# A change to a kernel

A Trainium2 kernel in Tile for eight cores. Each change is traced through the code before it is run; then its result is given, and at the end why.

## The inputs

From the reference program:

~~~python
D_MODEL = 2048
BATCH = 1
SEQ = 256
DEPTH = 2
CHUNK = 64
Q_BLOCK = 128
N_A = DEPTH // 2
N_B = DEPTH - N_A
PLE_DIM = 256
RMS_EPS = 1e-6
NEG_INF = -1e30
SB_HEAD_DIM = 128
SB_HEADS = D_MODEL // SB_HEAD_DIM
SB_WIDTH = SB_HEADS * SB_HEAD_DIM
QK_NOPE_DIM = 128
QK_ROPE_DIM = 64
V_HEAD_DIM = 128
MLA_HEADS = D_MODEL // V_HEAD_DIM
Q_LORA_RANK = D_MODEL // 4
KV_LORA_RANK = D_MODEL // 4
MLA_WIDTH = MLA_HEADS * V_HEAD_DIM
QK_HEAD_DIM = QK_NOPE_DIM + QK_ROPE_DIM
ROPE_THETA = 10000.0
DEPTH_2 = 1
MIX_WIDTH = D_MODEL
ATTN_WIDTH = MIX_WIDTH // 2
CONV_WIDTH = MIX_WIDTH - ATTN_WIDTH
N_HEADS = 8
HEAD_DIM = ATTN_WIDTH // N_HEADS
QK_DIM = HEAD_DIM // 2
CONV_K = 3
D_FF = ((8 * D_MODEL + 3 * 256 - 1) // (3 * 256)) * 256
N_BUCKETS = 32
MAX_DISTANCE = 128
NORM_EPS = 1e-6
SUBLN_EPS = 1e-5
IN_COLS = 3 * ATTN_WIDTH + 3 * CONV_WIDTH
_drawn_inputs = setup_float32
def setup_float32(seed=0):
    out = dict(first_inputs(seed))
    for name, value in second_inputs(seed + 1).items():
        if name != "x":
            out[name + "_2"] = value
    return out
def setup_float32(seed=0):
    import zlib
    import numpy as np
    out = dict(_drawn_inputs(seed))
    spreads = {}
    factors = {'lambda_q2_2': 8.0,
     'lambda_k2_2': 8.0,
     'subln_gain_2': 31.068,
     'conv_norm_gain_2': 22.538,
     'norm_ffn_post_2': 2.675,
     'lambda_q1_2': 64.0,
     'lambda_k1_2': 8.0}
    for name, (base, spread) in spreads.items():
        noise = np.random.default_rng([zlib.crc32(name.encode()), seed]).standard_normal(out[name].shape)
        drawn = base * np.exp(spread * noise) if base else spread * noise
        out[name] = __import__('jax').numpy.asarray(drawn.astype(out[name].dtype))
    for name, factor in factors.items():
        out[name] = (out[name] * factor).astype(out[name].dtype)
    return out
def setup_inputs():
    return {k: jnp.asarray(v).astype(jnp.bfloat16) for k, v in setup_float32(0).items()}
~~~

## The kernel

This version passes the check below. Parts that the changes do not touch are left out, as marked.

~~~python
import math
import ml_dtypes
import numpy as np
import concourse.bass as bass
from concourse import mybir
BF = mybir.dt.bfloat16
F32 = mybir.dt.float32
ALU = mybir.AluOpType
ACT = mybir.ActivationFunctionType
AX = mybir.AxisListType
ALL8 = ("core_a", "core_b", "hbm")
GROUPS = [list(range(8))]
NEG = -1e30
D = 2048
T = 256
EPS = 1e-6
def input_shard_spec():
    c3 = (None, None, ALL8)
    return {
        "norm_post": (None, ALL8),
        "w_out_a": c3,
        "w_uq": c3,
        "w_out_b": c3,
        "w_uk": (None, ALL8),
        "w_uv": (None, ALL8),
        "w_ple_proj": c3,
# ... lines 27 to 36 left out
def bucket(n):
    if n < 16:
        return n
    v = 16 + int(math.log(n / 16.0) / math.log(8.0) * 16 + 1e-9)
    return min(v, 31)
def const_tables():
# ... lines 43 to 57 left out
    cos, sin = np.cos(ang), np.sin(ang)
    cf = np.concatenate([np.concatenate([cos] * 4, axis=0), np.concatenate([-sin, sin, -sin, sin], axis=0)], axis=1)
    sel = np.zeros((8, 2 * 128))
    sel[0:4, 0:128] = 1.0 / 512
# ... lines 62 to 64 left out
    pt[4:8, :, 1] = 1.0
    return ident.astype(bf), cb, oh.astype(bf), cf.astype(np.float32), sel.astype(bf), pt
class InOrder:
    def __init__(self, tc, engine):
        self.tc, self.engine = tc, engine
    def __getattr__(self, name):
        call = getattr(self.engine, name)
        def ordered(*args, **how):
            return self.tc.keep_in_program_order(call(*args, **how))
        return ordered
class PoolOrder:
    def __init__(self, tc):
        self.tc, self.last = tc, None
    def run(self, call, ins=lambda r: r):
        if self.last is None:
            r = call()
        else:
            with self.tc.issue_after(self.last.ins):
                r = call()
        self.last = ins(r)
        return r
    def tensor_tensor(self, *args):
        return self.run(lambda: self.tc.nc.gpsimd.tensor_tensor(*args))
class Exchange:
    def __init__(self, tc, outs, sems, pool):
        self.pool = pool
        self.ctx = tc.collective(replica_groups=GROUPS, shared_outs=outs, sems=sems)
        self.cc = self.ctx.__enter__()
        self.n = 0
    def send(self, dst, src, **how):
        sem = self.cc.sems[self.n]
        self.n += 1
        inc = self.pool.run(lambda: self.cc.remote_dma_broadcast_einops(dst, src, remote_sem=sem, **how), lambda _: self.cc.last_trigger)
        self.cc.wait_inc(sem, inc, acquire=[dst])
    def close(self):
        self.ctx.__exit__(None, None, None)
def kernel(tc, ins, outs):
    from contextlib import ExitStack
    with ExitStack() as es:
        body(tc, tc.nc, ins, outs, es)
HALF = "R p f -> S p R f"
ROW = "R p f -> S (R p) f"
def body(tc, nc, ins, outs, es):
    G, SY = nc.gpsimd, nc.sync
    V, S, PE = [InOrder(tc, e) for e in (nc.vector, nc.scalar, nc.tensor)]
    PO = PoolOrder(tc)
    def load(out, in_, **how):
        tc.keep_in_program_order(SY.dma_start(out=out, in_=in_, **how))
    cst = es.enter_context(tc.sbuf_pool(name="cst", bufs=1))
# ... lines 114 to 119 left out
    def ps(shape=(128, 256), dt=F32):
        return psp.tile(list(shape), dt, tag="ps", name="ps")
    def t1k(dt=F32, tag="t1k", bufs=8):
        return tmp.tile([128, 256], dt, tag=tag, name=tag, bufs=bufs)
    def b1k(tag, bufs=3):
        return t1k(BF, tag, bufs)
# ... lines 126 to 128 left out
    oh_d = nc.inline_tensor(oh_np, name="oh_tab")
    cf_d = nc.inline_tensor(cf_np, name="cf_tab")
    sel_d = nc.inline_tensor(sel_np, name="sel_tab")
    pt_d = nc.inline_tensor(pt_np, name="pt_tab")
    def vec(ap):
        return ap.rearrange("(c p) -> c p", p=128)
    def wview(ap):
        return ap.rearrange("(c p) n -> p c n", p=128)
    xr = wp.tile([128, 2, D], BF, tag="w", name="xr")
    xv = ins["x"][0].rearrange("(b p) n -> p b n", p=128)
    def load_x(eng, i):
        return eng.dma_start(out=xr[:, :, i * 512:(i + 1) * 512], in_=xv[:, :, i * 512:(i + 1) * 512])
    idt = cst.tile([128, 128], BF, name="idt")
    gra = cst.tile([16, 128], BF, name="gra")
# ... lines 143 to 150 left out
    pid = SY.partition_id()
    pid4 = SY.snap(pid % 4)
    low = SY.snap(1 - pid // 4)
    high = SY.snap(pid // 4)
    def wtile(name):
        return wp.tile([128, 16, 256], BF, tag="w", name=name)
    def load_cols(name, view, n=8, t=None, lo=0, hi=None):
        t = wtile(name) if t is None else t
        step = 16 // n
        for i in range(lo, n if hi is None else hi):
            load(out=t[:, i * step:(i + 1) * step, :], in_=view[:, i * step:(i + 1) * step, :])
        return t
    wia = wview(ins["w_in_a"][0])
    def load_a(name, o):
        return load_cols(name, wia[:, :, bass.ds(pid * 256 + o * D, 256)], 4)
    wk, wq = load_a("wk", 1), load_a("wq", 0)
    cb = cst.tile([128, 6, 128], BF, name="cb")
    cbv = cb_d[:, :].rearrange("p (k n) -> p k n", n=128)
    load(out=cb[:, 0:2], in_=cbv[:, 0:2])
    neg_u, mask_a, mask_b, anti, dup64, same32b = [cb[:, i, :] for i in range(6)]
    wg, wv = load_a("wg", 3), load_a("wv", 2)
    off = {}
    nrow = 0
    wz = cst.tile([128, 256], BF, name="wz")
    V.memset(wz[:], 0.0)
    gr = cst.tile([128, 128], BF, name="gr")
    V.memset(gr[:], 0.0)
    def rows(name, ap, n, eng=G):
        nonlocal nrow
        eng.dma_start(out=gr[nrow:nrow + n, :], in_=ap)
        off[name] = nrow
        nrow += n
# ... lines 183 to 189 left out
    rows("ffnpre", vec(ins["norm_ffn_pre_2"][0]), 16)
    rows("ffnown", vec(ins["norm_ffn_pre_2"][0])[bass.ds(pid * 2, 2), :], 2, SY)
    rows("kvnown", vec(ins["kv_norm"][:])[bass.ds(pid * 2, 2), :], 2, SY)
    rows("convw", ins["conv_w_2"][0], 3)
    rows("convg", vec(ins["conv_norm_gain_2"][0]), 1)
    rows("subln", vec(ins["subln_gain_2"][0]), 1)
    rows("qln", vec(ins["q_latent_norm"][0])[bass.ds(pid4, 1), :], 1, SY)
    rows("kvln", vec(ins["kv_latent_norm"][:])[bass.ds(pid4, 1), :], 1, SY)
    ptt = cst.tile([128, 2], F32, name="ptt")
    load(out=ptt[:], in_=pt_d[bass.ds(pid, 1), :, :].rearrange("o p k -> (o p) k"))
    sel = cst.tile([8, 256], BF, name="sel")
    G.dma_start(out=sel[:], in_=sel_d[:, :])
    selq, selkv = sel[:, 0:128], sel[:, 128:256]
    lamr = act.tile([128, 4, 64], BF, name="lamr")
    for i, nm in enumerate(("lambda_q1_2", "lambda_k1_2", "lambda_q2_2", "lambda_k2_2")):
        G.dma_start(out=lamr[:, i, :], in_=ins[nm][0].partition_broadcast(128))
    oh = act.tile([32, 384], BF, name="oh")
    G.dma_start(out=oh[:], in_=oh_d[:, :])
    rb = act.tile([32, 1], BF, name="rb")
    G.dma_start(out=rb[:], in_=ins["rel_bias_2"][:, :])
    xo = act.tile([128, 2, 256], BF, name="xo")
    load(out=xo[:], in_=ins["x"][0].rearrange("(b p) n -> p b n", p=128)[:, :, bass.ds(pid * 256, 256)])
    pr = act.tile([128, 2, 2, 256], BF, name="pr")
    load(out=pr[:], in_=ins["p"][:, 0].rearrange("d (b p) n -> p d b n", p=128))
    wpp = act.tile([128, 2, 2, 256], BF, name="wpp")
    load(out=wpp[:], in_=ins["w_ple_proj"][:, :, :].rearrange("d (c p) n -> p d c n", p=128))
    woa = load_cols("woa", wview(ins["w_out_a"][0]))
    wpg0 = load_cols("wpg0", wview(ins["w_ple_gate"][0]), 8, None, 0, 4)
    LNQ_A, LNQ_B, LNQ_2 = -0.5 * math.log(128.0), -0.5 * math.log(192.0), -0.5 * math.log(64.0)
    cs = cst.tile([128, 8], F32, name="cs")
    for i, val in enumerate((EPS, 1e-5, LNQ_A, LNQ_B, LNQ_2)):
        V.memset(cs[:, i:i + 1], val)
    ones = cst.tile([128, 128], BF, name="ones")
    V.memset(ones[:], 1.0)
    neg_1 = cst.tile([128, 128], BF, name="neg_1")
    V.memset(neg_1[:], -1.0)
    ones128 = cst.tile([128, 128], BF, name="ones128")
    V.memset(ones128[:], 1.0 / 128)
    sel2048 = cst.tile([8, 128], BF, name="sel2048")
    V.memset(sel2048[:], 1.0 / 2048)
    sel1024 = cst.tile([8, 128], BF, name="sel1024")
    V.memset(sel1024[:], 1.0 / 1024)
    identf = cst.tile([128, 128], F32, name="identf")
    V.tensor_copy(identf[:], ident)
    def rsqrt(dst, src, scale=1.0, eps=0, ln_scale=None, power=-0.5):
        t = tmp.tile(list(src.shape), F32, tag="ln%d" % src.shape[-1], name="ln", bufs=3)
        S.activation(t[:], src, ACT.Ln, bias=cs[0:src.shape[0], eps:eps + 1], scale=scale)
        bias = 0.0 if ln_scale is None else cs[0:src.shape[0], ln_scale:ln_scale + 1]
        S.activation(dst, t[:], ACT.Exp, scale=power, bias=bias)
        return t
    def rsqrt0(dst, src):
        t = tmp.tile(list(src.shape), F32, tag="ln%d" % src.shape[-1], name="ln", bufs=3)
        S.activation(t[:], src, ACT.Ln)
        S.activation(dst, t[:], ACT.Exp, scale=-0.5)
        return t
    EXP_LN, EXP_TANH = "natural_log_exp_and_others", "exp_and_others"
    def sigmoid(dst, src):
        t = t1k(F32, "sgm", 3)
        n = src.shape[0]
        S.activation(t[0:n, :], src, ACT.Exp, scale=-1.0)
        S.activation(t[0:n, :], t[0:n, :], ACT.Ln, bias=1.0)
        S.activation(dst, t[0:n, :], ACT.Exp, scale=-1.0)
    scr = cst.tile([128, 16], BF, name="scr")
    ngate = 0
    def gate(ap):
        nonlocal ngate
        load(out=scr[0:1, ngate:ngate + 1], in_=ap)
        ngate += 1
    wrm = psw.tile([128, 512], F32, name="wrm")
    def warm(n):
        for _ in range(n):
            PE.matmul(wrm[:, 0:256], lhsT=wz[:, 0:128], rhs=wz[:], start=True, stop=True)
    xT = agp.tile([128, 16, 256], BF, tag="ag", name="xT")
    xg = agp.tile([128, 16, 256], BF, tag="ag", name="xg")
    ssq8 = act.tile([128, 2, 4], F32, name="ssq8")
    ssq = act.tile([128, 2], F32, name="ssq")
    junk = agp.tile([128, 2, 512], BF, tag="ag", name="junk")
    gpre0 = cst.tile([128, 16], F32, name="gpre0")
    warm(11)
    def transpose_x(q):
        pt = ps((128, 4, 256), BF)
        for c in range(4):
            for b in range(2):
                PE.transpose(pt[:, c, b * 128:(b + 1) * 128], xr[:, b, (4 * q + c) * 128:(4 * q + c + 1) * 128], ident)
        return pt
    def take_x(q, pt):
        if q == 1:
            for c in range(4):
                S.activation(xg[:, 4 * q + c, :], pt[:, c, :], ACT.Identity, scale=gpre0[:, 4 * q + c:4 * q + c + 1])
        else:
            V.tensor_tensor(xg[:, 4 * q:4 * q + 4, :], pt[:], gpre0[:, 4 * q:4 * q + 4].unsqueeze(2).to_broadcast([128, 4, 256]), ALU.mult)
        for b in range(2):
            S.activation(junk[:, b, :], xr[:, b, q * 512:(q + 1) * 512], ACT.Square, accum_out=ssq8[:, b, q:q + 1])
    def k_part(q):
        for h in range(2):
            for c in range(4 * q, 4 * q + 4):
                PE.matmul(pks[h][:], lhsT=wk[:, c, h * 128:(h + 1) * 128], rhs=xg[:, c, :], start=c == 0, stop=c == 15)
# ... lines 287 to 299 left out
    rt_a = act.tile([128, 2], F32, name="rt_a")
    V.tensor_reduce(ssq[:], ssq8[:], AX.X, ALU.add)
    lnt_a = rsqrt(rt_a[:], ssq[:], 1.0 / D)
    rt_ab = act.tile([128, 2], BF, name="rt_ab")
# ... lines 304 to 306 left out
    def mm(p, lhsTs, rhss, start=True, stop=True):
        n = len(lhsTs)
        for i in range(n):
            PE.matmul(p, lhsT=lhsTs[i], rhs=rhss[i], start=start and i == 0, stop=stop and i == n - 1)
    def cols(w, m, n=128):
        return [w[:, c, m * 128:m * 128 + n] for c in range(16)]
# ... lines 313 to 318 left out
    r_a = act.tile([128, 256], F32, name="r_a", tag="rx", bufs=2)
    V.tensor_copy(r_a[:], prb[:])
    rq_a = act.tile([128, 256], F32, name="rq_a", tag="rx", bufs=2)
    V.tensor_scalar(rq_a[:], prb[:], 128.0 ** -0.5, None, ALU.mult)
    mm(pqs[1][:], cols(wq, 1), xgs)
    kT = act.tile([128, 2, 256], BF, name="kT", tag="bk")
    qT = act.tile([128, 2, 256], BF, name="qT", tag="bq")
# ... lines 326 to 329 left out
    r_ah = act.tile([128, 256], F32, name="r_ah", tag="rr", bufs=4)
    V.tensor_scalar(r_ah[:], r_a[:], 0.5, None, ALU.mult)
    zs, wts = [], []
    def z_scores(h):
# ... lines 334 to 338 left out
        na = tmp.tile([128, 384], F32, tag="na", name="na")
# ... lines 340 to 342 left out
        sp = tmp.tile([128, 384], BF, tag="sp", name="sp")
        V.scalar_tensor_tensor(sp[:], z[:], 0.0, na[:], ALU.max, ALU.add)
        zs.append((z, sp))
    def weights(h):
        z, sp = zs[h]
        PE.matmul(z[:, 0:256], lhsT=neg_u, rhs=sp[:, 0:256], start=False, stop=False, skip_group_check=True)
        PE.matmul(z[:, 128:256], lhsT=neg_1[:], rhs=sp[:, 256:384], start=False, stop=True, skip_group_check=True)
        PE.matmul(z[:, 256:384], lhsT=neg_u, rhs=sp[:, 256:384], start=False, stop=True, skip_group_check=True)
        wT = tmp.tile([128, 384], BF, tag="wT", name="wT")
        S.activation(wT[:], z[:], ACT.Exp)
        wts.append(wT)
    vA = act.tile([128, 2, 256], BF, name="vA", tag="bv")
    def v_a(b):
        p = ps()
        mm(p[:], [xg[:, c, b * 128:(b + 1) * 128] for c in range(16)], [wv[:, c, :] for c in range(16)])
        S.activation(vA[:, b, :], p[:], ACT.Identity, scale=rt_a[:, b:b + 1])
    gss = [t1k(), t1k()]
    sgs = [t1k(), t1k()]
    def silu_tanh(m, p):
        V.tensor_tensor(gss[m][:], p[:], r_ah[:], ALU.mult)
        S.activation(sgs[m][:], gss[m][:], ACT.Tanh)
    def silu_mult(m):
        V.scalar_tensor_tensor(sgs[m][:], sgs[m][:], 1.0, gss[m][:], ALU.add, ALU.mult)
    z_scores(0)
    pgs_ = [ps()]
    mm(pgs_[0][:], cols(wg, 0)[0:5], xgs[0:5], stop=False)
    z_scores(1)
    mm(pgs_[0][:], cols(wg, 0)[5:16], xgs[5:16], start=False)
    weights(0)
    S.preload_act_table_set(EXP_TANH)
    silu_tanh(0, pgs_[0])
    v_a(0)
    weights(1)
    v_a(1)
    PE.matmul(wrm[:, 256:384], lhsT=gr[:], rhs=ident, start=True, stop=True)
    gn = cst.tile([128, 128], F32, name="gn")
    V.tensor_copy(gn[:], wrm[:, 256:384])
    silu_mult(0)
    def gain(name, n=1, i=0):
        return gn[:, off[name] + i:off[name] + i + n]
    def pv_out(p, v, w, h0, n=128):
        PE.matmul(p[:, 0:256], lhsT=v[:, 0, h0:h0 + n], rhs=w[:, 0:256], start=True, stop=False, skip_group_check=True)
        PE.matmul(p[:, 128:256], lhsT=v[:, 1, h0:h0 + n], rhs=w[:, 256:384], start=False, stop=True, skip_group_check=True)
    def ag_tile(name):
        return agp.tile([128, 2, 8, 256], BF, tag="ag", name=name)
    def st_tile(name):
        return act.tile([8, 256], BF, name=name, tag="st", bufs=2)
    pxo = ps((128, 2, 256), BF)
    for m in range(2):
        for b in range(2):
            PE.transpose(pxo[:, m, b * 128:(b + 1) * 128], xo[:, b, m * 128:(m + 1) * 128], ident)
    x_own = act.tile([128, 2, 256], F32, name="x_own", tag="res", bufs=2)
    S.copy(x_own[:], pxo[:])
    def ple_transpose(d, copy=True):
        pT = act.tile([128, 2, 256], BF, name=f"pT{d}", tag="pT")
        pp = ps((128, 2, 256), BF)
        for c in range(2):
            for b in range(2):
                PE.transpose(pp[:, c, b * 128:(b + 1) * 128], pr[:, d, b, c * 128:(c + 1) * 128], ident)
        if copy:
            S.copy(pT[:], pp[:])
        return pT, pp
    oAll = ag_tile("oAll")
    ex = Exchange(tc, [oAll[:]], 2, PO)
    oA = act.tile([128, 2, 256], BF, name="oA", tag="bo")
    pgs_.append(ps())
    mm(pgs_[1][:], cols(wg, 1)[0:5], xgs[0:5], stop=False)
    pos = [ps(), ps()]
    for h in range(2):
        pv_out(pos[h], vA, wts[h], h * 128)
    mm(pgs_[1][:], cols(wg, 1)[5:16], xgs[5:16], start=False)
    pT0, pp0 = ple_transpose(0, False)
    V.tensor_tensor(oA[:, 0, :], pos[0][:], sgs[0][:], ALU.mult)
    ex.send(oAll[:, 0], oA[:, 0], repeat=HALF)
    silu_tanh(1, pgs_[1])
    V.tensor_tensor(gss[1][:], pos[1][:], gss[1][:], ALU.mult)
    V.scalar_tensor_tensor(oA[:, 1, :], sgs[1][:], 1.0, gss[1][:], ALU.add, ALU.mult)
    ex.send(oAll[:, 1], oA[:, 1], repeat=HALF)
    ex.close()
    S.copy(pT0[:], pp0[:])
    gate(oA[0:1, 1, 0:1])
    cf = cst.tile([128, 512], F32, name="cf")
    load(out=cf[:], in_=cf_d[:, :])
    wkr = act.tile([128, 2, 128], BF, name="wkr", tag="k2")
    load(out=wkr[:, :, 0:64], in_=wview(ins["w_dkv"][:, :])[:, bass.ds(pid * 2, 2), 512:576])
    load_cols("wpg0", wview(ins["w_ple_gate"][0]), 8, wpg0, 4)
    wc = wp.tile([128, 16, 128], BF, tag="w", name="wc")
    wcv = (wview(ins["w_in_b"][0]), wview(ins["w_dkv"][:, :]))
    def load_wc(k):
        for i in range(4):
            load(out=wc[:, 4 * i:4 * i + 4], in_=wcv[k][:, 4 * i:4 * i + 4, bass.ds(pid4 * 128, 128)], cond=(low, high)[k])
    load(out=cb[:, 2:6], in_=cbv[:, 2:6])
    gb = cst.tile([128, 6, 16], BF, name="gb")
    gC = cst.tile([128, 1], F32, name="gC")
    gmix = cst.tile([128, 2], F32, name="gmix")
    gsub = cst.tile([128, 1], F32, name="gsub")
    nlam = act.tile([128, 1], F32, name="nlam")
    def gain_constants():
        tg = tmp.tile([128, 16], F32, tag="tg", name="tg")
        V.tensor_scalar(tg[:], gain("pre1", 16), ptt[:, 0:1], None, ALU.mult)
        V.scalar_tensor_tensor(gb[:, 0], gain("kvn", 16), ptt[:, 1:2], tg[:], ALU.mult, ALU.add)
        for i, nm in enumerate(("kvn", "pre1", "mixpre", "ffnpre")):
            V.tensor_copy(gb[:, 1 + i], gain(nm, 16))
        V.tensor_scalar(gC[:], gain("qln"), ptt[:, 0:1], None, ALU.mult)
        V.scalar_tensor_tensor(gC[:], gain("kvln"), ptt[:, 1:2], gC[:], ALU.mult, ALU.add)
        V.tensor_tensor(gmix[:], gain("mixpost", 2), gain("ffnown", 2), ALU.mult)
        V.tensor_scalar(gsub[:], gain("subln"), 0.8, None, ALU.mult)
    dcw = cst.tile([128, 3, 128], BF, name="dcw")
    def lambda_constant():
        for k in range(3):
            V.tensor_scalar(dcw[:, k], ident, gain("convw", 1, k), None, ALU.mult)
        lam = act.tile([128, 2], F32, name="lam")
        lp = tmp.tile([128, 2, 64], F32, tag="lp", name="lp", bufs=1)
        V.tensor_tensor(lp[:], lamr[:, 0:4:2, :], lamr[:, 1:4:2, :], ALU.mult)
        V.tensor_reduce(lam[:], lp[:], AX.X, ALU.add)
        S.activation(lam[:], lam[:], ACT.Exp)
        V.tensor_tensor(nlam[:], lam[:, 1:2], lam[:, 0:1], ALU.subtract)
        V.tensor_scalar(nlam[:], nlam[:], -0.2, None, ALU.add)
    def scale_w(w, i, n, eng=V):
        eng.tensor_tensor(w, w, gb[:, i].unsqueeze(2).to_broadcast([128, 16, n]), ALU.mult)
    def chunks(allt, j):
        return [allt[:, j, rr, :] for rr in range(8)]
    def wcols(w, j, m, n=128):
        return [w[:, 2 * rr + j, m * 128:m * 128 + n] for rr in range(8)]
    def ple_proj(d, pT):
        hp = act.tile([128, 2, 256], F32, name=f"hpp{d}", tag="hpp", bufs=2)
        for m in range(2):
            p = ps()
            mm(p[:], [wpp[:, d, c, m * 128:(m + 1) * 128] for c in range(2)], [pT[:, c, :] for c in range(2)])
            S.activation(hp[:, m], p[:], ACT.Copy, scale=0.5)
        return hp
    def pre_gate(y, wpg, rhss, m):
        p = []
        def part(lo, hi, copy=True):
            if lo == 0:
                p.append(ps())
            mm(p[0][:], cols(wpg, m)[lo:hi], rhss[lo:hi], start=lo == 0, stop=hi == 16)
            if hi == 16 and copy:
                S.copy(y[:, m], p[0][:])
            return p[0]
        return part
    S.preload_act_table_set(EXP_LN)
    ypre = act.tile([128, 2, 256], F32, name="ypre0", tag="ypre")
    pre_a = [pre_gate(ypre, wpg0, xTs, m) for m in range(2)]
    pre_a[0](0, 8)
    hpp = ple_proj(0, pT0)
    gain_constants()
    def row_mm(sqs):
        p = ps((1, 256))
        for i, sq in enumerate(sqs):
            PE.matmul(p[:], lhsT=ones[:, 0:1], rhs=sq, start=i == 0, stop=i == len(sqs) - 1)
        return p
    def row_stat(sqs, name):
        p = row_mm(sqs)
        row = act.tile([1, 256], BF, name=name, tag="row", bufs=2)
        S.copy(row[:], p[:])
        return row
    def sum_bc(st, sel_):
        p = ps()
        PE.matmul(p[:], lhsT=sel_, rhs=st[:], start=True, stop=True)
        return p
    def rbc_of(st, sel_, name, ln_scale=None):
        p = sum_bc(st, sel_)
        r = act.tile([128, 256], F32, name=name, tag="rr", bufs=4)
        t = rsqrt(r[:], p[:], ln_scale=ln_scale)
        return r, t
    def rtok_of(st, sel_, name):
        p = ps((128, 2))
        for b in range(2):
            PE.matmul(p[:, b:b + 1], lhsT=st[:, b * 128:(b + 1) * 128], rhs=sel_[:, 0:1], start=True, stop=True)
        r = act.tile([128, 2], F32, name=name)
        rsqrt(r[:], p[:])
        return r
    def out_proj(oall, wo, post, tagname, fill):
        goAll = ag_tile(tagname + "go")
        st = st_tile(tagname + "st1")
        ex = Exchange(tc, [goAll[:], st[:]], 3, PO)
        p = [ps(), ps()]
        for m in range(2):
            mm(p[m][:], wcols(wo, 0, m), chunks(oall, 0), stop=False)
        go = act.tile([128, 2, 256], BF, name="go", tag="go")
        sqs = []
        for m in range(2):
            mm(p[m][:], wcols(wo, 1, m), chunks(oall, 1), start=False)
            sq = b1k("sq")
            V.tensor_scalar(go[:, m, :], p[m][:], gain(post, 1, m), None, ALU.mult)
            if m == 0:
                ex.send(goAll[:, m], go[:, m], repeat=HALF)
            S.activation(sq[:], p[m][:], ACT.Square)
            sqs.append(sq[:])
        fill(0)
        row = row_stat(sqs, tagname + "row1")
        ex.send(st[:], row[:], repeat=ROW)
        ex.send(goAll[:, 1], go[:, 1], repeat=HALF)
        ex.close()
        fill(1)
        return go, goAll, st, sqs[1]
    def gate_stage(go, goAll, st, wpg, ys, hp, x_in, tagname, fill, late=None, part=None):
        xAll = ag_tile(tagname + "xAll")
        st2 = st_tile(tagname + "st2")
        ex = Exchange(tc, [xAll[:], st2[:]] + ([part[1][:]] if part else []), 4 if part else 3, PO)
        py = [ps(), ps()]
        mm(py[0][:], wcols(wpg, 0, 0), chunks(goAll, 0), stop=False)
# ... lines 546 to 553 left out
        r = act.tile([128, 256], F32, name=tagname + "r1", tag="rr", bufs=4)
        rsqrt(r[:], psum[:])
        S.preload_act_table_set(EXP_TANH)
        xb = act.tile([128, 2, 256], BF, name=tagname + "xb", tag="xb")
        xn = act.tile([128, 2, 256], F32, name=tagname + "xn", tag="res", bufs=2)
        sqs = []
        x1 = [t1k(F32, "x1", 2) for _ in range(2)]
        for m in range(2):
            PO.tensor_tensor(x1[m][:], go[:, m], r[:], ALU.mult)
            PO.tensor_tensor(x1[m][:], x1[m][:], x_in[:, m], ALU.add)
        t, sig = [t1k(), t1k()], [t1k(), t1k()]
        def gate_in(m, step):
            if step == 0:
                V.tensor_tensor(t[m][:], py[m][:], r[:], ALU.mult)
            else:
                V.tensor_tensor(t[m][:], t[m][:], ys[m], ALU.add)
                S.activation(sig[m][:], t[m][:], ACT.Tanh, scale=0.5)
        def gate_out(m, step):
            if step == 0:
                V.scalar_tensor_tensor(t[m][:], sig[m][:], 1.0, hp[:, m], ALU.add, ALU.mult)
            else:
                V.tensor_tensor(xb[:, m], t[m][:], x1[m][:], ALU.add)
                ex.send(xAll[:, m], xb[:, m], repeat=HALF)
        gate_in(0, 0)
        gate_in(0, 1)
        gate_out(0, 0)
        gate_out(0, 1)
        gate_in(1, 0)
        gate_in(1, 1)
        fill(0)
        gate_out(1, 0)
        gate_out(1, 1)
        for m in range(2):
            sq = b1k("sq")
            S.activation(sq[:], xb[:, m], ACT.Square)
            sqs.append(sq[:])
        if part:
            scale_wc(0, V)
            scale_wc(1, PO)
            pp_ = ps()
            mm(pp_[:], [part[0][:, m, :] for m in range(2)], [xb[:, m] for m in range(2)])
        row = row_stat(sqs, tagname + "row2")
        ex.send(st2[:], row[:], repeat=ROW)
        if part:
            pb_ = b1k("kab", 1)
            V.tensor_copy(pb_[:], pp_[:])
            ex.send(part[1][:], pb_[:], repeat=HALF)
        ex.close()
        for m in range(2):
            V.tensor_tensor(xn[:, m], t[m][:], x1[m][:], ALU.add)
        fill(1)
        fill(2)
        return xn, xAll, st2, sqs[1]
    bm = act.tile([128, 256], BF, name="bm")
    rv = act.tile([1, 384], BF, name="rv")
    V.memset(rv[:, 256:384], NEG)
    rv_d = nc.dram_tensor("rv_scratch", [1, 384], BF)
    def rel_bias():
        pb = ps((1, 384))
        PE.matmul(pb[:], lhsT=rb[:], rhs=oh[:], start=True, stop=True)
        S.copy(rv[:, 0:256], pb[:, 0:256])
    def rel_bias_store():
        S.dma_start(out=rv_d[:, :], in_=rv[:])
    def rel_bias_back():
        row = rv_d[:, :]
        S.dma_start(out=bm[:], in_=bass.AP(row.tensor, row.offset, [[1, 128], [1, 256]]))
    def fill_a(part):
        if part == 0:
            pre_a[0](8, 11)
        else:
            pre_a[0](11, 16)
            pre_a[1](0, 5)
    def scale_wc(j, eng):
        w = wc[:].rearrange("p (r j) n -> p j r n", j=2)[:, j]
        eng.tensor_tensor(w, w, gb[:, 0].rearrange("p (r j) -> p j r", j=2)[:, j].unsqueeze(2).to_broadcast([128, 8, 128]), ALU.mult)
    hps = [hpp, None]
    go, goAll, st, row = out_proj(oAll, woa, "post0", "a", fill_a)
    gate(row[0:1, 0:1])
    load_wc(0)
    vgb = wview(ins["w_in_b"][0])[:, :, bass.ds(512 + pid * 256, 256)]
    wgb = wtile("wgb")
    krAll = wp.tile([128, 8, 256], BF, tag="w", name="krAll")
    wuq = act.tile([128, 4, 2, 192], BF, name="wuq", tag="wuq")
    for i in range(4):
        load(out=wuq[:, i], in_=ins["w_uq"][0][i * 128:(i + 1) * 128, :].rearrange("p (h n) -> p h n", h=2))
    load_cols("wgb", vgb, 4, wgb, 0, 2)
    load_wc(1)
    cos_t, sin_t = cf[:, 0:256], cf[:, 256:512]
    wqr = act.tile([128, 4, 2, 128], BF, name="wqr")
    wuk = act.tile([128, 4, 256], BF, name="wuk", tag="wuk")
    wuv = act.tile([128, 4, 256], BF, name="wuv", tag="wuv")
    wob = wtile("wob")
    wpg1 = wtile("wpg1")
    win2 = wview(ins["w_in_2"][0])
    w2 = [wtile(f"w2_{k}") for k in range(3)]
    def load2(blocks, lo=0, hi=4):
        for b in blocks:
            for i in range(lo, hi):
                load(out=w2[b // 2][:, 4 * i:4 * i + 4, (b % 2) * 128:(b % 2) * 128 + 128], in_=win2[:, 4 * i:4 * i + 4, bass.ds(pid * 128 + b * 1024, 128)])
    def scale2(b, eng=V, lo=0, n=16):
        w = w2[b // 2][:, lo:lo + n, (b % 2) * 128:(b % 2) * 128 + 128]
        eng.tensor_tensor(w, w, gb[:, 3, lo:lo + n].unsqueeze(2).to_broadcast([128, n, 128]), ALU.mult)
    ys_a = [ypre[:, 0], None]
    def late_a(part):
        if part == 0:
            pre_a[1](5, 10)
        else:
            ys_a[1] = pre_a[1](10, 16, False)[:]
            rope_weights()
    def rope_weights():
        V.tensor_tensor(wkr[:, :, 0:64], wkr[:, :, 0:64], gain("kvnown", 2).unsqueeze(2).to_broadcast([128, 2, 64]), ALU.mult)
        for i in range(2):
            V.tensor_copy(wkr[:, :, 64 + i * 32:96 + i * 32], wkr[:, :, (i ^ 1) * 32:(i ^ 1) * 32 + 32])
    def fill_ga(part):
        if part == 0:
            hps.extend(ple_transpose(1, False))
            warm(14)
        elif part == 1:
            S.copy(hps[2][:], hps[3][:])
    x2, x2All, st2, row2 = gate_stage(go, goAll, st, wpg0, ys_a, hpp, x_own, "a", fill_ga, late_a, (wkr, krAll))
    hpp1 = hps[1]
    gate(row2[0:1, 0:1])
    load(out=wuk[:], in_=wview(ins["w_uk"][:, :]))
    def load_late():
        load(out=wuv[:], in_=wview(ins["w_uv"][:, :]))
        load_cols("wgb", vgb, 4, wgb, 2)
    def load_w(t, src, n=8):
        step = 16 // n
        for i in range(n):
            load(out=t[:, i * step:(i + 1) * step, :], in_=wview(src)[:, i * step:(i + 1) * step, :])
    cAll = agp.tile([128, 8, 256], BF, tag="ag", name="cAll")
    st3 = st_tile("st3")
    ex = Exchange(tc, [cAll[:], st3[:]], 2, PO)
    pc = ps()
    mm(pc[:], [wc[:, 2 * rr, :] for rr in range(8)], chunks(x2All, 0), stop=False)
    hpp1 = ple_proj(1, hps[2])
    rel_bias()
    mm(pc[:], [wc[:, 2 * rr + 1, :] for rr in range(8)], chunks(x2All, 1), start=False)
    x2s = [x2All[:, c % 2, c // 2, :] for c in range(16)]
    ub = act.tile([128, 256], BF, name="ub")
    S.activation(ub[:], pc[:], ACT.Identity, scale=gC[:])
    ex.send(cAll[:], ub[:], repeat=HALF)
    usq = b1k("sq")
    S.activation(usq[:], pc[:], ACT.Square)
    S.preload_act_table_set(EXP_LN)
    def scale_gate(eng, lo, col):
        w = wgb[:, lo:lo + 8, col:col + 128]
        eng.tensor_tensor(w, w, gb[:, 2, lo:lo + 8].unsqueeze(2).to_broadcast([128, 8, 128]), ALU.mult)
    scale_gate(V, 0, 0)
    pg0 = ps()
    mm(pg0[:], cols(wgb, 0)[0:6], x2s[0:6], stop=False)
    psq = row_mm([usq[:]])
    psum2 = sum_bc(st2, sel2048[:])
    ms = act.tile([1, 256], F32, name="ms")
    V.tensor_scalar(ms[:], psum2[0:1, :], 128.0 * EPS, 128.0 * EPS * EPS, ALU.mult, ALU.add)
    pkr = ps()
    mm(pkr[:], [ident] * 8, [krAll[:, rr] for rr in range(8)])
    mm(pg0[:], cols(wgb, 0)[6:8], x2s[6:8], start=False, stop=False)
    row3 = act.tile([1, 256], BF, name="row3", tag="row", bufs=2)
    V.tensor_tensor(row3[:], psq[:], ms[:], ALU.add)
    ex.send(st3[:], row3[:], repeat=ROW)
    r2 = act.tile([128, 256], F32, name="r2", tag="rr", bufs=4)
    rsqrt(r2[:], psum2[:])
    ex.close()
    rel_bias_store()
    for h in range(2):
        V.tensor_copy(wqr[:, :, 0, h * 64:h * 64 + 64], wuq[:, :, h, 128:192])
        for i in range(2):
            V.tensor_copy(wqr[:, :, 1, h * 64 + i * 32:h * 64 + i * 32 + 32], wuq[:, :, h, 128 + (i ^ 1) * 32:160 + (i ^ 1) * 32])
    gate(usq[0:1, 0:1])
    load_late()
    load2((0,))
    load_w(wob, ins["w_out_b"][0])
    load_w(wpg1, ins["w_ple_gate"][1])
    for lo, col in ((0, 128), (8, 0), (8, 128)):
        scale_gate(PO, lo, col)
    csk = act.tile([128, 256], F32, name="csk")
    V.tensor_tensor(csk[0:64, :], cos_t[0:64, :], r2[0:64, :], ALU.mult)
    V.tensor_tensor(csk[64:128, :], sin_t[64:128, :], r2[64:128, :], ALU.mult)
    sgB = act.tile([128, 2, 256], F32, name="sgB")
    gB = [t1k(), t1k()]
    kab = b1k("kab", 1)
    V.tensor_tensor(kab[:], pkr[:], csk[:], ALU.mult)
    pqr = [ps(), ps()]
    for k in range(2):
        mm(pqr[k][:], [wqr[:, c, k, :] for c in range(4)], [cAll[:, c, :] for c in range(4)])
    prkv = sum_bc(st3, selkv)
    prt = ps((128, 4))
    for i, b in enumerate((1, 0)):
        PE.matmul(prt[:, i:i + 1], lhsT=st3[:, b * 128:(b + 1) * 128], rhs=selq[:, 0:1], start=True, stop=True)
    for b in range(2):
        PE.matmul(prt[:, 2 + b:3 + b], lhsT=st3[:, b * 128:(b + 1) * 128], rhs=selkv[:, 0:1], start=True, stop=True)
    qa, qb = t1k(), t1k()
    V.tensor_tensor(qa[:], pqr[0][:], cos_t, ALU.mult)
    V.tensor_tensor(qb[:], pqr[1][:], sin_t, ALU.mult)
    qr = act.tile([128, 256], BF, name="qr", tag="q2")
    V.tensor_tensor(qr[:], qa[:], qb[:], ALU.add)
    rkv = act.tile([128, 256], F32, name="rkv", tag="rr", bufs=4)
    rsqrt0(rkv[:], prkv[:])
    rtk = act.tile([128, 4], F32, name="rtk")
    lnt = rsqrt0(rtk[:], prt[:])
    rq_t = act.tile([128, 2], F32, name="rq_t")
    S.activation(rq_t[:], lnt[:, 0:2], ACT.Exp, scale=-0.5, bias=cs[:, 3:4])
    r2h = act.tile([128, 256], F32, name="r2h", tag="rx", bufs=2)
    V.tensor_scalar(r2h[:], r2[:], 0.5, None, ALU.mult)
    pk = [ps(), ps()]
    kn = act.tile([128, 2, 256], BF, name="kn", tag="bk")
    for h in range(2):
        mm(pk[h][:], [wuk[:, c, h * 128:(h + 1) * 128] for c in range(4)], [cAll[:, 4 + c, :] for c in range(4)])
        V.tensor_tensor(kn[:, h], pk[h][:], rkv[:], ALU.mult)
    pkd = ps()
    PE.matmul(pkd[:], lhsT=dup64, rhs=kab[:], start=True, stop=True)
    kr = act.tile([128, 256], BF, name="kr")
    S.copy(kr[:], pkd[:])
    pq = [ps(), ps()]
    qn = act.tile([128, 2, 256], BF, name="qn", tag="bq")
    for h in range(2):
        mm(pq[h][:], [wuq[:, c, h, 0:128] for c in range(4)], [cAll[:, c, :] for c in range(4)])
        S.copy(qn[:, h], pq[h][:])
    def softmax_rows(s, scale=None):
        mx = tmp.tile([128, 2], F32, tag="mx", name="mx", bufs=4)
        V.reduce_max(mx[:, 0:1], s[:, 0:256], AX.X, negate=True)
        V.reduce_max(mx[:, 1:2], s[:, 256:384], AX.X, negate=True)
        if scale is not None:
            V.tensor_tensor(mx[:], mx[:], scale, ALU.mult)
        e = tmp.tile([128, 384], F32, tag="na", name="e")
        sm = tmp.tile([128, 2], F32, tag="sm", name="sm", bufs=4)
        for i, (lo, hi) in enumerate(((0, 256), (256, 384))):
            S.activation(e[:, lo:hi], s[:, lo:hi], ACT.Exp, bias=mx[:, i:i + 1], scale=1.0 if scale is None else scale[:, i:i + 1], accum_out=sm[:, i:i + 1])
        return e, sm
    def transpose_w(w):
        p = ps((128, 384), BF)
        PE.transpose(p[:, 0:128], w[:, 256:384], ident)
        PE.transpose(p[:, 128:256], w[:, 0:128], ident)
        PE.transpose(p[:, 256:384], w[:, 128:256], ident)
        wT = tmp.tile([128, 384], BF, tag="wT", name="wT")
        V.tensor_copy(wT[:], p[:])
        return wT
    S.preload_act_table_set(EXP_TANH)
    scs = []
    for h in range(2):
        s = ps((128, 384))
        scs.append(s)
        hs = slice(h * 64, h * 64 + 64)
        PE.matmul(s[:, 0:256], lhsT=qn[:, h, 128:256], rhs=kn[:, h, :], start=True, stop=False, skip_group_check=True)
        PE.matmul(s[:, 0:256], lhsT=qr[hs, 128:256], rhs=kr[hs, :], start=False, stop=False, skip_group_check=True)
        PE.matmul(s[:, 128:256], lhsT=ident, rhs=mask_b, start=False, stop=True, skip_group_check=True)
        PE.matmul(s[:, 256:384], lhsT=qn[:, h, 0:128], rhs=kn[:, h, 0:128], start=True, stop=False, skip_group_check=True)
        PE.matmul(s[:, 256:384], lhsT=qr[hs, 0:128], rhs=kr[hs, 0:128], start=False, stop=False, skip_group_check=True)
        PE.matmul(s[:, 256:384], lhsT=ident, rhs=mask_b, start=False, stop=True, skip_group_check=True)
    ess = [softmax_rows(s, rq_t[:]) for s in scs]
    oBall = ag_tile("oBall")
    ex = Exchange(tc, [oBall[:]], 2, PO)
    oB = act.tile([128, 2, 256], BF, name="oB", tag="bo")
    vB = act.tile([128, 2, 256], BF, name="vB", tag="bv")
    pbs, wTs = [None] * 2, [None] * 2
    def probs(h):
        e, sm = ess[h]
        pbs[h] = tmp.tile([128, 384], BF, tag="pb", name="pb")
        V.reciprocal(sm[:], sm[:])
        V.tensor_scalar(pbs[h][:, 0:256], e[:, 0:256], sm[:, 0:1], None, ALU.mult)
        V.tensor_scalar(pbs[h][:, 256:384], e[:, 256:384], sm[:, 1:2], None, ALU.mult)
    def silu_b(m, p):
        V.tensor_tensor(gB[m][:], p[:], r2h[:], ALU.mult)
        S.activation(sgB[:, m], gB[m][:], ACT.Tanh)
    def silu_b_end(m):
        V.scalar_tensor_tensor(sgB[:, m], sgB[:, m], 1.0, gB[m][:], ALU.add, ALU.mult)
    probs(0)
    mm(pg0[:], cols(wgb, 0)[8:16], x2s[8:16], start=False)
    silu_b(0, pg0)
    pg1 = ps()
    mm(pg1[:], cols(wgb, 1)[0:8], x2s[0:8], stop=False)
    for b in range(2):
        p = ps()
        mm(p[:], [cAll[:, 4 + c, b * 128:(b + 1) * 128] for c in range(4)], [wuv[:, c, :] for c in range(4)])
        S.activation(vB[:, b, :], p[:], ACT.Identity, scale=rtk[:, 2 + b:3 + b])
    probs(1)
    for h in range(2):
        wTs[h] = transpose_w(pbs[h])
    silu_b_end(0)
    mm(pg1[:], cols(wgb, 1)[8:11], x2s[8:11], start=False, stop=False)
    pos = [ps(), ps()]
    for h in range(2):
        pv_out(pos[h], vB, wTs[h], h * 128)
    mm(pg1[:], cols(wgb, 1)[11:16], x2s[11:16], start=False)
    V.tensor_tensor(oB[:, 0, :], pos[0][:], sgB[:, 0], ALU.mult)
    ex.send(oBall[:, 0], oB[:, 0], repeat=HALF)
    silu_b(1, pg1)
    V.tensor_tensor(gB[1][:], pos[1][:], gB[1][:], ALU.mult)
    V.scalar_tensor_tensor(oB[:, 1, :], sgB[:, 1], 1.0, gB[1][:], ALU.add, ALU.mult)
    ex.send(oBall[:, 1], oB[:, 1], repeat=HALF)
    ex.close()
    ypre1 = act.tile([128, 2, 256], F32, name="ypre1", tag="ypre")
    S.preload_act_table_set(EXP_LN)
    rel_bias_back()
    scale2(0, PO)
    lambda_constant()
    gate(oB[0:1, 1, 0:1])
    load2((1,), 0, 3)
    pre_b = [pre_gate(ypre1, wpg1, x2s, m) for m in range(2)]
    pre_b[0](0, 16)
    def fill_b(part):
        if part == 0:
            pre_b[1](0, 3)
        elif part == 1:
            scale2(1, V, 0, 12)
            pre_b[1](3, 16)
    go, goAll, st, row = out_proj(oBall, wob, "post1", "b", fill_b)
    gate(row[0:1, 0:1])
    load2((1,), 3)
    load2((4,))
    def fill_gb(part):
        if part == 0:
            warm(22)
        elif part == 2:
            S.preload_act_table_set(EXP_LN)
            scale2(1, V, 12, 4)
            scale2(4)
            warm(2)
    x4, x4All, st4, row4 = gate_stage(go, goAll, st, wpg1, [ypre1[:, m] for m in range(2)], hpp1, x2, "b", fill_gb)
    gate(row4[0:1, 0:1])
    load2((2, 5, 3))
    wo2 = load_cols("wo2", wview(ins["w_out_2"][0]))
    wgf, wuf = [None] * 3, [None] * 3
    vgf, vuf = wview(ins["w_gate_2"][0]), wview(ins["w_up_2"][0])
    def ffn_w(dst, nm, g, v, n=256, lo=0, hi=8):
        if dst[g] is None:
            dst[g] = wtile(f"{nm}{g}")
        for i in range(lo, hi):
            load(out=dst[g][:, 2 * i:2 * i + 2, 0:n], in_=v[:, 2 * i:2 * i + 2, g * 256:g * 256 + n])
    ffn_w(wgf, "wgf", 0, vgf, 256, 0, 6)
    def early_parts(w, name):
        y = act.tile([128, 256], F32, name=name)
        xs = [x4fAll[:, c % 2, c // 2, :] for c in range(16)]
        p = []
        def first():
            p.append(ps())
            mm(p[0][:], cols(w, 0)[0:8], xs[0:8], stop=False)
        def second():
            mm(p[0][:], cols(w, 0)[8:16], xs[8:16], start=False)
            S.copy(y[:], p[0][:])
            return y
        return first, second
    def xj(w, k):
        return [[w[:, 2 * rr + j, k * 128:(k + 1) * 128] for rr in range(8)] for j in range(2)]
    def proj2(k):
        p = ps()
        for j in range(2):
            mm(p[:], xj(w2[k // 2], k % 2)[j], chunks(x4All, j), start=j == 0, stop=j == 1)
        return p
    pq2, pk2 = ps(), ps()
    for p_, k in ((pq2, 0), (pk2, 1)):
        mm(p_[:], xj(w2[0], k)[0], chunks(x4All, 0), stop=False)
    psum4 = sum_bc(st4, sel2048[:])
    r4 = act.tile([128, 256], F32, name="r4", tag="rr", bufs=4)
    ln4 = rsqrt(r4[:], psum4[:])
    r4s = act.tile([128, 256], F32, name="r4s", tag="rx", bufs=2)
    S.activation(r4s[:], ln4[:], ACT.Exp, scale=-0.5, bias=cs[:, 4:5])
    r4q = act.tile([128, 256], F32, name="r4q")
    S.activation(r4q[:], ln4[:], ACT.Exp, scale=-1.0)
    r4_t = rtok_of(st4, sel2048[:], "r4_t")
    x4fAll = ag_tile("x4fAll")
    for j in range(2):
        gj = gb[:, 4].rearrange("p (r j) -> p j r", j=2)[:, j].unsqueeze(2).to_broadcast([128, 8, 256])
        PO.tensor_tensor(x4fAll[:, j], x4All[:, j], gj, ALU.mult)
    scale2(5, PO)
    scale2(3, PO, 8, 8)
    for p_, k in ((pk2, 1), (pq2, 0)):
        mm(p_[:], xj(w2[0], k)[1], chunks(x4All, 1), start=False)
    k2 = act.tile([128, 256], BF, name="k2", tag="k2")
    V.tensor_tensor(k2[:], pk2[:], r4[:], ALU.mult)
    q2 = act.tile([128, 256], BF, name="q2", tag="q2")
    V.tensor_tensor(q2[:], pq2[:], r4s[:], ALU.mult)
    scale2(2, V, 0, 8)
    pv2 = ps((128, 2, 128))
    v2 = act.tile([128, 2, 128], BF, name="v2")
    def v_2(b):
        mm(pv2[:, b, :], [x4All[:, c % 2, c // 2, b * 128:(b + 1) * 128] for c in range(16)], [w2[1][:, c, 0:128] for c in range(16)])
    x4s = [x4All[:, c % 2, c // 2, :] for c in range(16)]
    pgc, phc, pgb = ps(), ps(), ps()
    def proj(p, b, lo, hi):
        mm(p[:], [w2[b // 2][:, c, (b % 2) * 128:(b % 2) * 128 + 128] for c in range(lo, hi)], x4s[lo:hi], start=lo == 0, stop=hi == 16)
# ... lines 936 to 945 left out
    es_ = [softmax_rows(s) for s in scs]
    scale2(2, V, 8, 8)
    proj(pgc, 4, 4, 16)
    for b in range(2):
# ... lines 950 to 956 left out
    wd = tmp.tile([128, 384], BF, tag="pb", name="wd")
# ... lines 958 to 962 left out
    V.tensor_tensor(tgc[:], pgc[:], r4q[:], ALU.mult)
    scale2(3, V, 0, 8)
    proj(phc, 5, 0, 5)
    po = ps()
# ... lines 967 to 975 left out
    hh = act.tile([128, 258], BF, name="hh")
# ... lines 977 to 982 left out
    st5 = st_tile("st5")
    ex = Exchange(tc, [acAll[:], st5[:]], 3, PO)
    ac = act.tile([128, 2, 256], BF, name="ac", tag="bo")
    ra = t1k()
# ... lines 987 to 997 left out
    fT = act.tile([128, 6, 256], BF, name="fT", tag="wuq")
# ... lines 999 to 1008 left out
    st6 = st_tile("st6")
    ex = Exchange(tc, [mAll[:], st6[:]], 3, PO)
    pa = [ps(), ps()]
    for m in range(2):
# ... lines 1013 to 1019 left out
    rc = act.tile([128, 256], F32, name="rc", tag="rr", bufs=4)
    rsqrt(rc[:], psum5[:])
    mb = act.tile([128, 2, 256], BF, name="mb", tag="mb")
    mix = act.tile([128, 2, 256], F32, name="mix")
# ... lines 1024 to 1043 left out
    def wide(nm):
        return [wp.tile([128, 8, 512], BF, tag="w", name=f"{nm}{k}") for k in range(2)]
    def load_wide(t, v, k):
        for i in range(4):
            load(out=t[k][:, 2 * i:2 * i + 2, 0:448], in_=v[:, 8 * k + 2 * i:8 * k + 2 * i + 2, 256:704])
    wgw, wuw = wide("wgw"), wide("wuw")
    for t_, v_, k in ((wgw, vgf, 0), (wgw, vgf, 1), (wuw, vuf, 0)):
        load_wide(t_, v_, k)
    pmg, pmu = ps(), ps()
    def m_part(p_, w_, j, lo, hi):
        mm(p_[:], [w_[:, 2 * rr + j, 0:128] for rr in range(lo, hi)], chunks(mAll, j)[lo:hi], start=j == 0 and lo == 0, stop=j == 1 and hi == 8)
# ... lines 1055 to 1060 left out
    r6b = act.tile([128, 256], BF, name="r6b")
    ln6 = rsqrt(r6b[:], psum6[:])
    r6 = act.tile([128, 256], F32, name="r6", tag="rr", bufs=4)
    S.activation(r6[:], ln6[:], ACT.Exp, scale=-0.5)
    x5g = ag_tile("x5g")
    for lo, n, eng in ((0, 1, V), (6, 2, PO), (1, 1, V), (2, 1, V), (3, 1, V), (4, 2, V)):
        r6q = r6b[:].unsqueeze(1).to_broadcast([128, n, 256])
        for j in range(2):
# ... lines 1069 to 1072 left out
    x5t = act.tile([128, 8, 2, 32], F32, name="x5t", tag="wuv")
    ex = Exchange(tc, [st7[:], x5t[:]], 2, PO)
    x5 = act.tile([128, 2, 256], F32, name="x5", tag="res", bufs=2)
    sqs = []
# ... lines 1077 to 1082 left out
    def xk(c):
        return x5g[:, c % 2, c // 2, :]
    def unit(w, lo, c0=0, c1=16, p=None):
        p = ps() if p is None else p
        for c in range(c0, c1):
            PE.matmul(p[:], lhsT=w[c // 8][:, c % 8, lo:lo + 128], rhs=xk(c), start=c == 0, stop=c == 15)
        return p
    def gate_of(p):
        h = t1k()
        V.tensor_tensor(h[:], p[:], r5[:], ALU.mult)
        th = t1k()
        sigmoid(th[:], h[:])
        V.tensor_tensor(h[:], h[:], r5[:], ALU.mult)
        return h, th
    def glu(k, g, up):
        h, th = g
        V.tensor_tensor(h[:], h[:], th[:], ALU.mult)
        V.tensor_tensor(fT[:, k, :], up[:], h[:], ALU.mult)
# ... lines 1101 to 1117 left out
    for k in range(3):
        t = wp.tile([128, 2, D], BF, tag="w", name=f"wd{k}")
        for j in range(2):
            kk = 2 * k + j
            n = 128 if kk < 5 else 64
            for i in range(2):
                load(out=t[0:n, j, i * 1024:(i + 1) * 1024], in_=wdn[kk * 128:kk * 128 + n, i * 1024:(i + 1) * 1024])
        wd_.append(t)
    load(out=wd_[2][64:128, 1, :], in_=wdn[0:64, :])
    gfb = act.tile([128, 512], BF, name="gfb")
    for i in range(4):
        load(out=gfb[i * 32:(i + 1) * 32, :], in_=ins["norm_ffn_post_2"][0][i * 512:(i + 1) * 512].partition_broadcast(32))
    for k in range(2):
        PO.run(lambda: G.tensor_copy(wgw[k][:, :, 448:512], wuw[k][:, :, 384:448]))
    pg2 = unit(wgw, 0)
    pg3 = unit(wgw, 128, 0, 4)
    psum7 = sum_bc(st7, sel2048[:])
    unit(wgw, 128, 4, 16, pg3)
    r5 = act.tile([128, 256], F32, name="r5", tag="rr", bufs=4)
# ... lines 1137 to 1144 left out
    x5p = act.tile([128, 2, 2, 4, 32], F32, name="x5p", tag="wuk")
# ... lines 1146 to 1162 left out
    x5T = act.tile([128, 512], F32, name="x5T", tag="hpp", bufs=2)
# ... lines 1164 to 1167 left out
    same32 = cst.tile([128, 128], F32, name="same32")
# ... lines 1169 to 1171 left out
    snd = agp.tile([128, 4, 8, 4, 32], BF, tag="ag", name="snd")
    rcv = agp.tile([128, 4, 8, 4, 32], BF, tag="ag", name="rcv")
    ex = Exchange(tc, [rcv[:]], 4, PO)
    fgT = act.tile([128, 512], F32, name="fgT")
    part = act.tile([128, 4], F32, name="part")
    fsq = b1k("sq")
    def total(q):
        p = ps((128, 128))
        for rr in range(8):
            PE.matmul(p[:], lhsT=rcv[:, q, rr].rearrange("p m t -> p (m t)"), rhs=ident, start=rr == 0, stop=rr == 7)
        S.activation(fsq[:, 0:128], p[:], ACT.Square, accum_out=part[:, q:q + 1])
        V.tensor_tensor(fgT[:, q * 128:(q + 1) * 128], p[:], gfb[:, q * 128:(q + 1) * 128], ALU.mult)
# ... lines 1184 to 1207 left out
    fs = act.tile([128, 1], F32, name="fs")
    rsqrt(fs[:], pfs[:])
    oT = act.tile([128, 2, 256], BF, name="oT")
    fin = ag_tile("fin")
    ex = Exchange(tc, [fin[:]], 2, PO)
    for hf in range(2):
        hs = slice(hf * 256, hf * 256 + 256)
# ... lines 1215 to 1222 left out
~~~

## The check

Each version is built for the chip and then run in the instruction-level simulator with its race detector on. The run must end, and the outputs must be finite and agree with the reference within bounds. A version can fail by a data race, a semaphore race, a deadlock, NaN or inf, wrong values, a read of memory that it has not written, or a refusal by the build. The simulator fills memory that was never written with NaN and refuses most reads of bytes that still belong to an earlier tile. Tile gives a tile its slot at its first write; tiles of one tag take their slots in the order in which the code first writes them, while other ready work may be reordered; a deadlock over slots is found when the kernel is built.

## Change 1, to the kernel above

~~~diff
--- before.py
+++ after.py
@@ -422,15 +422,14 @@
     S.copy(pT0[:], pp0[:])
     gate(oA[0:1, 1, 0:1])
     cf = cst.tile([128, 512], F32, name="cf")
-    load(out=cf[:], in_=cf_d[:, :])
     wkr = act.tile([128, 2, 128], BF, name="wkr", tag="k2")
     load(out=wkr[:, :, 0:64], in_=wview(ins["w_dkv"][:, :])[:, bass.ds(pid * 2, 2), 512:576])
     load_cols("wpg0", wview(ins["w_ple_gate"][0]), 8, wpg0, 4)
     wc = wp.tile([128, 16, 128], BF, tag="w", name="wc")
     wcv = (wview(ins["w_in_b"][0]), wview(ins["w_dkv"][:, :]))
     def load_wc(k):
-        for i in range(4):
-            load(out=wc[:, 4 * i:4 * i + 4], in_=wcv[k][:, 4 * i:4 * i + 4, bass.ds(pid4 * 128, 128)], cond=(low, high)[k])
+        for i in range(2):
+            load(out=wc[:, 8 * i:8 * i + 8], in_=wcv[k][:, 8 * i:8 * i + 8, bass.ds(pid4 * 128, 128)], cond=(low, high)[k])
     load(out=cb[:, 2:6], in_=cbv[:, 2:6])
     gb = cst.tile([128, 6, 16], BF, name="gb")
     gC = cst.tile([128, 1], F32, name="gC")
@@ -629,14 +628,13 @@
     hps = [hpp, None]
     go, goAll, st, row = out_proj(oAll, woa, "post0", "a", fill_a)
     gate(row[0:1, 0:1])
-    load_wc(0)
     vgb = wview(ins["w_in_b"][0])[:, :, bass.ds(512 + pid * 256, 256)]
     wgb = wtile("wgb")
     krAll = wp.tile([128, 8, 256], BF, tag="w", name="krAll")
     wuq = act.tile([128, 4, 2, 192], BF, name="wuq", tag="wuq")
     for i in range(4):
         load(out=wuq[:, i], in_=ins["w_uq"][0][i * 128:(i + 1) * 128, :].rearrange("p (h n) -> p h n", h=2))
-    load_cols("wgb", vgb, 4, wgb, 0, 2)
+    load_wc(0)
     load_wc(1)
     cos_t, sin_t = cf[:, 0:256], cf[:, 256:512]
     wqr = act.tile([128, 4, 2, 128], BF, name="wqr")
@@ -673,8 +671,10 @@
     x2, x2All, st2, row2 = gate_stage(go, goAll, st, wpg0, ys_a, hpp, x_own, "a", fill_ga, late_a, (wkr, krAll))
     hpp1 = hps[1]
     gate(row2[0:1, 0:1])
-    load(out=wuk[:], in_=wview(ins["w_uk"][:, :]))
+    load_cols("wgb", vgb, 4, wgb, 0, 2)
     def load_late():
+        load(out=cf[:], in_=cf_d[:, :])
+        load(out=wuk[:], in_=wview(ins["w_uk"][:, :]))
         load(out=wuv[:], in_=wview(ins["w_uv"][:, :]))
         load_cols("wgb", vgb, 4, wgb, 2)
     def load_w(t, src, n=8):
@@ -722,7 +722,7 @@
             V.tensor_copy(wqr[:, :, 1, h * 64 + i * 32:h * 64 + i * 32 + 32], wuq[:, :, h, 128 + (i ^ 1) * 32:160 + (i ^ 1) * 32])
     gate(usq[0:1, 0:1])
     load_late()
-    load2((0,))
+    load2((0,), 0, 2)
     load_w(wob, ins["w_out_b"][0])
     load_w(wpg1, ins["w_ple_gate"][1])
     for lo, col in ((0, 128), (8, 0), (8, 128)):
@@ -846,28 +846,29 @@
     ypre1 = act.tile([128, 2, 256], F32, name="ypre1", tag="ypre")
     S.preload_act_table_set(EXP_LN)
     rel_bias_back()
-    scale2(0, PO)
     lambda_constant()
     gate(oB[0:1, 1, 0:1])
-    load2((1,), 0, 3)
+    load2((0,), 2)
+    load2((1,), 0, 1)
     pre_b = [pre_gate(ypre1, wpg1, x2s, m) for m in range(2)]
     pre_b[0](0, 16)
     def fill_b(part):
         if part == 0:
             pre_b[1](0, 3)
         elif part == 1:
-            scale2(1, V, 0, 12)
+            scale2(0)
+            scale2(1, V, 0, 4)
             pre_b[1](3, 16)
     go, goAll, st, row = out_proj(oBall, wob, "post1", "b", fill_b)
     gate(row[0:1, 0:1])
-    load2((1,), 3)
+    load2((1,), 1)
     load2((4,))
     def fill_gb(part):
         if part == 0:
             warm(22)
         elif part == 2:
             S.preload_act_table_set(EXP_LN)
-            scale2(1, V, 12, 4)
+            scale2(1, V, 4, 12)
             scale2(4)
             warm(2)
     x4, x4All, st4, row4 = gate_stage(go, goAll, st, wpg1, [ypre1[:, m] for m in range(2)], hpp1, x2, "b", fill_gb)
~~~

### Trace

1. Inventory, in diff order.
   - Hunk 1: the load of `cf` (pool `cst`) leaves its early place. `load_wc` goes from four DMAs of 4 chunks to two of 8, into `wc` (tag "w").
   - Hunk 2: `load_wc(0)` moves below the `wuq` loads; the first half of `wgb` (tag "w") is no longer loaded there.
   - Hunk 3: that half of `wgb` is now loaded after `gate(row2[0:1, 0:1])`. `wuk` and `cf` are loaded inside `load_late`.
   - Hunk 4: `load2((0,), 0, 2)` loads half of block 0 of `w2[0]`.
   - Hunk 5: `scale2(0, PO)` goes. The rest of block 0 and the first quarter of block 1 are loaded after `gate(oB...)`. `scale2(0)` and `scale2(1, V, 0, 4)` run in `fill_b(1)`. `load2((1,), 1)` and `scale2(1, V, 4, 12)` finish block 1.
   - No PSUM tile, no explicit semaphore and no new name is touched.

2. Is `cf` read before its new load? Its printed readers go through `cos_t, sin_t = cf[:, 0:256], cf[:, 256:512]`, which only forms views. The first printed data reads are the two `csk` operations, then `qa` and `qb`. In program order the text runs `gate(usq[0:1, 0:1])`, `load_late()` (with `load(out=cf[:], ...)`), the `load2`, `wob` and `wpg1` loads, the three `scale_gate(PO, ...)`, and only then `csk`. The write is traced ahead of the reads, so Tile makes a read-after-write dependency. `rope_weights`, which runs inside `gate_stage`, uses `wkr` and `gain` only. Part of `gate_stage` is left out, and nothing printed suggests a use of `cf` there. The `csk` lines stand below the call of `load_late()`.

3. `wuk`: who reads it first? `mm(pk[h][:], [wuk[:, c, h * 128:(h + 1) * 128] ...])` follows `rkv` and `rtk`, well after `load_late()`. One DMA writes all of [128, 4, 256]. The later `x5p` shares tag "wuk" and is first written much later, so the order inside that tag stands. No fault here.

4. `load_wc` trips. i=0: `wc[:, 0:8]` from view chunks 0:8, shape [128, 8, 128] on both sides. i=1: `wc[:, 8:16]`. Together 16 chunks, the same bytes as 4×4. Each run is 128 bf16, 256 bytes, and there are 8 runs per partition, far under the 65,535 descriptors per engine that the Trainium skill's DMA page gives as the limit. The conditions are `low = 1 - pid // 4` and `high = pid // 4`: cores 0–3 take k=0 and cores 4–7 take k=1, so exactly one pass writes. Both calls come before `gate_stage`, where `scale_wc(0, V)` and `scale_wc(1, PO)` read `wc`. The matmuls into `pc` come later still. The coverage is whole.

5. Does the moved `wgb` load reach its readers? `load_cols("wgb", vgb, 4, wgb, 0, 2)` has step 4, so i=0 writes chunks 0:4 and i=1 chunks 4:8. It stands right after the gate on `row2`. The first reader is `scale_gate(V, 0, 0)`, chunks 0:8, columns 0:128, after the `ub` send. Then `cols(wgb, 0)[0:6]` and `[6:8]` use scaled chunks 0–7. `load_late` brings i=2 and 3, chunks 8:16, before `scale_gate` at (0,128), (8,0) and (8,128). `cols(wgb, 0)[8:16]` and `cols(wgb, 1)` come after those. Each quarter is scaled once, after its load.

6. The order of first writes within tag "w" changes. Earlier: `wc`, `wgb`, `krAll`, then `w2_0`, `wob`, `wpg1`. Now: `wc`, then `krAll` in `gate_stage`, then `wgb`, then `w2_0`, `wob`, `wpg1`. Can this close a slot cycle? The pool's `bufs` is in left-out lines. Counting first writes, `xr`, `wk`, `wq`, `wg`, `wv`, `woa`, `wpg0`, `wc` are 1 to 8, `krAll` is 9 and `wgb` 10. `krAll` now asks for a slot one place earlier. `wgb` asks one place later, and its load is also issued later. The last to be released of the earlier tiles outside `wc` is `wpg0`, read last by `pre_a[1](10, 16, False)` in `late_a`, presumably called within `gate_stage`; that read waits for no `wgb`. `wc` itself is last read in the `pc` matmuls, which need `x2All` and the scaled `wc`, not `wgb`. No reader in that chain waits on a `wgb` load. Nor does the `krAll` exchange need it: its data come from `wkr` and `xb`.

7. The SP queue is kept in program order, so could its head wait on something behind it? The new sequence is: `gate(row)`, `wuq`, `wc` twice, `gate(row2)`, `wgb` 0:8, `gate(usq)`, `cf`, `wuk`, `wuv`, `wgb` 8:16, `w2_0` half, `wob`, `wpg1`. `row2` is the second square of `xb`; its inputs need `wpg0`, `wc` and `wkr`, all loaded ahead. `usq` comes from `pc`, which needs only `wc` and `x2All`. ScalarE and TensorE work ahead of `usq` does not read `wgb` in program order: `scale_gate(V, 0, 0)` and the `pg0` matmul follow it. Loads behind `gate(usq)` are read only by later instructions. No cycle forms.

8. Block 0 of `w2[0]`, with `lo, hi` as chunk groups of 4. `load2((0,), 0, 2)`: i=0 and 1, chunks 0:8, columns 0:128. `load2((0,), 2)`: i=2 and 3, chunks 8:16. Block 1: `load2((1,), 0, 1)` gives chunks 0:4 in columns 128:256, and `load2((1,), 1)` gives i=1 to 3, chunks 4:16. All groups are loaded once.

9. Scaling. `scale2(0)` defaults to V, lo=0, n=16: chunks 0:16, in `fill_b(1)`, after both halves were loaded in program order. `scale2(1, V, 0, 4)`: chunks 0:4, loaded by then. `scale2(1, V, 4, 12)` takes lo=4, n=12, so `lo:lo + n` is 4:16; it runs in `fill_gb(2)`, after `load2((1,), 1)`. 4 + 12 = 16, no chunk twice and none missed. `pq2` and `pk2` read `w2[0]` after `gate_stage` returns. The gain `gb[:, 3]` is written in `gain_constants`, long before.

10. Can `scale2(0)` on the in-order VectorE stall what SP awaits? It waits for the loads behind `gate(oB[0:1, 1, 0:1])`, and `oB` is written by earlier VectorE work. `gate(row)` after `out_proj` waits for a square of `p[1]` on ScalarE, issued before `fill(1)`. Matmuls in `pre_b[1]` read only `wpg1` and `x2s`. Removing `scale2(0, PO)` only drops a link from the Pool chain; `last` stays the trigger of the second `oBall` send. The operands stay bf16 in SBUF on matching partitions, legal for VectorE.

11. The forecast is a pass. The riskiest new arrangement is the swap of `krAll` and `wgb` in tag "w", since the pool's depth is not printed; what closes it is that every release ahead of them is independent of `wgb`, whose first reader is `scale_gate(V, 0, 0)`. Next comes `cf`, closed by `load_late()` preceding `csk`. Should it fail, a slot deadlock would be the likelier way.

Verdict before the run: it passes the check (chance of passing: 90 in 100).

### Result

The version passed the check.

## Why change 1 passed

A near version read memory that it had not written, or went out of bounds:

~~~text
concourse.bass_interp.WorkerFailure: Worker process crashed during simulation: 2 (exit code 1), 6 (exit code 1)
Worker 2 raised RuntimeError: Attempt to read data for sbuf tensor w2_0_671 (id: 92) accessed memory that's potentially conflicting with
- xr_115 (line 137, id: 6)
(The other workers' errors are in this exception's `raised`, and on stderr.)
~~~

From that version to this one:

~~~diff
--- before.py
+++ after.py
@@ -847,5 +847,4 @@
     S.preload_act_table_set(EXP_LN)
     rel_bias_back()
-    scale2(0, PO)
     lambda_constant()
     gate(oB[0:1, 1, 0:1])
@@ -858,4 +857,5 @@
             pre_b[1](0, 3)
         elif part == 1:
+            scale2(0)
             scale2(1, V, 0, 4)
             pre_b[1](3, 16)
~~~

The place most easily broken is block 0 of `w2[0]`, because half of its load moved. `load2((0,), 0, 2)` fills chunks 0:8 early, and `load2((0,), 2)` fills chunks 8:16 only after `gate(oB[0:1, 1, 0:1])`. A scale over all 16 chunks must stand after both.

In the near version `scale2(0, PO)` stands between `rel_bias_back()` and `lambda_constant()`, ahead of `load2((0,), 2)`. With the defaults `lo=0, n=16` it multiplies chunks 0:16 in place, so it reads chunks 8:16 before any line has written them. Tile takes dependencies in the order of the code, so the later load cannot serve that read. The message fits: a read of `w2_0_671` met bytes still counted as `xr_115`, an earlier tile of the same tag "w". It names the tiles, not the instruction; the two versions differ only in where and on which engine block 0 is scaled, so the reader is `scale2(0, PO)`.

In this version `scale2(0)` stands in `fill_b(1)`, which `out_proj` calls after both loads are traced. The kernel before the change could keep `scale2(0, PO)` early because `load2((0,))` had loaded all four groups by then.

The rule that most reads of an earlier tile's bytes are refused comes from the check's description.

The trace in hindsight. The forecast was right. Steps 8 and 9 decided it: 8:16 is loaded by `load2((0,), 2)`, and `scale2(0)` runs "after both halves were loaded in program order". Step 10 says that removing `scale2(0, PO)` "only drops a link from the Pool chain"; that holds for the Pool order which it discusses, but it leaves out that the removal is required once `load2((0,), 2)` stands below that line. Step 7 is wrong that `row2` needs `wc`: both squares of `xb` stand ahead of `scale_wc` in `gate_stage`, and no printed line ahead of them there reads `wc`. The `wc` loads stand ahead of `gate(row2[0:1, 0:1])` anyway, so the conclusion of step 7 is not touched. Step 11 ranked the swap of `krAll` and `wgb` as riskiest and a slot deadlock as the likelier failure; the near run broke at `w2_0` instead. Steps 2 and 6 leaned on left-out lines of `gate_stage`, and step 6 also on the pool's unprinted depth. The pass settles for the build and the simulator that the new order of tag "w" does not deadlock and that `cf` is not read too early. Nothing ran on a chip.

To carry over. When a tile's load is split and part of it moves later, check that every in-place scale over the whole tile is moved below the last part, using the default bounds of the helper that scales it.
